# A change to a kernel

A Trainium2 kernel in Tile. Each change is traced through the code before it is run; then its result is given, and at the end why.

## The inputs

From the reference program:

~~~python
D_MODEL = 1024
BATCH = 1
SEQ = 256
DEPTH = 1
DA_HEADS = 8
DA_HEAD_DIM = 64
DA_V_DIM = 2 * DA_HEAD_DIM
DA_QK_W = DA_HEADS * 2 * DA_HEAD_DIM
DA_V_W = DA_HEADS * DA_V_DIM
Q_BLOCK = 128
DIL_PAIRS = ((128, 1), (512, 4), (2048, 16))
DIL_HEADS_PER_GROUP = 4
DIL_HEADS = DIL_HEADS_PER_GROUP * len(DIL_PAIRS)
DIL_HEAD_DIM = 64
DIL_W = DIL_HEADS * DIL_HEAD_DIM
DIL_OUT_W = DIL_HEADS_PER_GROUP * DIL_HEAD_DIM
N_BRANCH = 2
IN_COLS = 2 * DA_QK_W + DA_V_W + 3 * DIL_W + N_BRANCH * D_MODEL
ROPE_THETA = 500000.0
ROT_DIM = 16
D_FF = 2816
EPS = 1e-6
NEG = -1e30
N_META = 16
D_HY = 512
HY_GROUPS = 8
HY_SHORT = 3
HY_EMB = 33
HY_BANDS = (HY_EMB - 1) // 2
HY_FFN = 64
HY_TARGET = 1e-2
HY_DECAY_HI = 0.3
HY_DECAY_LO = 1.5
D_RG = 1024
RG_HEADS = 8
RG_HEAD_DIM = D_RG // RG_HEADS
RG_CONV = 4
RG_C = 8.0
PEER_HEADS = 8
N_KEYS = 128
N_EXPERTS = N_KEYS * N_KEYS
D_KEY = 256
D_HALF = D_KEY // 2
PEER_TOPK = 16
PEER_CHUNK = 16
D_IN = 3 * D_HY + 2 * D_RG + 2 * D_MODEL
def setup_inputs(seed=0):
    out = dict(first_inputs(seed))
    for name, value in second_inputs(seed + 1).items():
        if name != "x":
            out[name + "_2"] = value
    return out
def setup_inputs(seed=0):
    import zlib
    import numpy as np
    out = dict(_drawn_inputs(seed))
    spreads = {}
    factors = {'g_final_2': 8.287,
     'g_mix_2': 2.815,
     'b_gate_2': 7.675,
     'hy_conv_b_2': 2.895,
     'hy_b1_2': 2.889,
     'hy_freq_2': 8.0,
     'rg_gate_b_2': 27.47,
     'g_ffn_2': 30.728,
     'rg_conv_b_2': 6.03}
    for name, (base, spread) in spreads.items():
        noise = np.random.default_rng([zlib.crc32(name.encode()), seed]).standard_normal(out[name].shape)
        drawn = base * np.exp(spread * noise) if base else spread * noise
        out[name] = __import__('jax').numpy.asarray(drawn.astype(out[name].dtype))
    for name, factor in factors.items():
        out[name] = (out[name] * factor).astype(out[name].dtype)
    return out
~~~

## The kernel

This version passes the check below. Parts that the changes do not touch are left out, as marked.

~~~python
import math
from contextlib import ExitStack
from itertools import chain
import numpy as np
import concourse.bass as bass
from concourse import mybir
from concourse._compat import with_exitstack
F32 = mybir.dt.float32
F32R = mybir.dt.float32r
BF16 = mybir.dt.bfloat16
I32 = mybir.dt.int32
U32 = mybir.dt.uint32
AF = mybir.ActivationFunctionType
ALU = mybir.AluOpType
AX = mybir.AxisListType
PSUM = bass.MemoryType.PSUM
D = 1024
T = 256
META = 16
L = T + META
# ... lines 21 to 26 left out
SWAP = list(range(8, 16)) + list(range(8)) + list(range(16, 32))
HALVES = (slice(0, 512), slice(512, 1024))
FREE_ACC, FREE_MM = ("tr", "tr", "acc", "acc"), ("tr", "tr", "mm", "mm")
DA_SCALE = 0.125
LAM_INIT = 0.8 - 0.6 * math.exp(-0.3 * 0)
TC = ((0, 91), (91, 91), (182, 90))
NF = L + 1
FC = 91
RAW, NH, NL, AHEAD = 3, 4, 4, 4
MAGIC = 12582912.0
INV2PI = float(np.float32(1.0 / (2.0 * math.pi)))
TWO_PI = 2.0 * math.pi
PI_A = float(np.float32(6.28125))
PI_B = float(np.float32(TWO_PI - 6.28125))
PI_C = float(np.float32(TWO_PI - 6.28125 - float(np.float32(TWO_PI - 6.28125))))
PRE1, PREM, PRE2, MIX, FFN = range(5)
POST1, POSTM, POST2, FINAL = range(4)
def _col_blocks(w, nk, per):
    k, c = w.shape
    a = w.reshape(nk, 128, c // (128 * per), per, 128).transpose(2, 1, 3, 0, 4)
    return a.reshape(-1, 128, 1024)
def _row_blocks(w):
    return w.reshape(-1, 128, 1024)
def _ffn_stream(w_gu, w_down):
    gu = _col_blocks(w_gu, 8, 1)
    dn = _row_blocks(w_down)
    out = []
    for j in range(NFF):
        out += [gu[j], gu[NFF + j]]
        if 0 < j < NFF - 2:
# ... lines 57 to 63 stand in the diff
    w = a["w_in"][0]
# ... lines 65 to 81 stand in the diff
    w = a["w_in_2"][0]
    hy, rx, rg, gl = np.split(w, np.cumsum([1536, 1024, 1024]), axis=1)
    units += list(_col_blocks(rx, 8, 1))
    hyb = _col_blocks(hy, 8, 1)
    units += list(hyb[4:]) + list(hyb[:4])
    ho = _col_blocks(a["hy_out_2"][0], 4, 2)
    units += list(_col_blocks(gl, 8, 1)) + list(ho[:3])
    units += list(_col_blocks(rg, 8, 1)) + list(ho[3:]) + list(_col_blocks(a["rg_out_2"][0], 8, 1))
    units += list(_row_blocks(a["w_out_2"][0]))
    units += list(_col_blocks(a["peer_wq_2"][0], 8, 1))
    units = np.stack(units)
    u = a["peer_u_2"][0].reshape(128, 128, 8, 128).transpose(1, 3, 2, 0).reshape(128, 128, 1024)
    v = a["peer_v_2"][0].reshape(128, 128, 1024).transpose(1, 0, 2)
    v = np.concatenate([v[124:], v[:124]], axis=0)
    return units, np.ascontiguousarray(u), np.ascontiguousarray(v)
COLS = {}
def _columns(a):
    parts = []
    n = 0
    def put(name, x):
        nonlocal n
        COLS[name] = n
        n += x.shape[1]
        parts.append(x.astype(np.float32, copy=False))
    def chan(x):
        return np.ascontiguousarray(x.reshape(-1, 128).T)
    def pad(x):
        return np.concatenate([x, np.zeros((128 - x.shape[0], x.shape[1]), np.float32)], axis=0)
# ... lines 110 to 114 left out
    put("g_subln", a["g_subln"][0][:, None])
    put("g_pre", np.concatenate([chan(a[n]) for n in ("g_pre_ffn1", "g_pre_mix", "g_pre_ffn2", "g_mix_2",
                                                      "g_ffn_2")], axis=1))
    lam = np.stack([a["lambda_q1"][0], a["lambda_q2"][0], a["lambda_k1"][0], a["lambda_k2"][0]], axis=1)
# ... lines 119 to 126 left out
    mlp = np.stack([a["hy_b1_2"][0], a["hy_freq_2"][0, 0], a["hy_b2_2"][0], a["hy_freq_2"][0, 1]], axis=1)
    put("mlp", pad(mlp))
    return np.concatenate(parts, axis=1)
def _constants():
    import ml_dtypes
    c = {}
    c["ident"] = np.eye(128, dtype=np.float32)
# ... lines 134 to 136 left out
    for win, dil in ((128, 1), (512, 4), (2048, 16)):
        ok = ((q - k) % dil == 0) & (np.abs(q - k) <= win // 2)
        masks.append(np.where(ok, 0.0, NEG))
# ... lines 140 to 166 left out
    z = np.concatenate([tt, np.cos(bands * w), -np.sin(bands * w)], axis=-1).astype(np.float32)
    c["zT"] = np.ascontiguousarray(z.T)
    c["iota"] = np.broadcast_to(np.arange(128, dtype=np.float32), (128, 128)).copy()
    return c
def host_layout(a):
# ... lines 172 to 178 left out
    d["cols"] = _columns(a)
    d["hy_w1"] = a["hy_w1_2"][0]
    d["hy_w2"] = a["hy_w2_2"][0]
    d["hy_w3"] = np.concatenate([a["hy_w3_2"][0], a["hy_b3_2"]], axis=0)
# ... lines 183 to 187 left out
class Stream:
    def __init__(self, nc, pool, srcs):
# ... lines 190 to 193 left out
        self.pool_every = 0
    def load_to(self, n):
        while self.loaded < min(n, len(self.src)):
# ... lines 197 to 200 left out
    def split_to(self, n):
        nc = self.nc
        while self.done < min(n, len(self.src)):
            i = self.done
            self.load_to(i + 1)
            raw = self.raw.pop(i)
            h = self.pool.tile([128, 1024], F32R, tag="wh", name="wh", bufs=NH)
            lo = self.pool.tile([128, 1024], F32R, tag="wl", name="wl", bufs=NL)
            nc.scalar.copy(h, raw)
            eng = nc.gpsimd if self.pool_every and i % self.pool_every == 0 else nc.vector
            eng.tensor_tensor(lo, raw, h.bitcast(F32), op=ALU.subtract)
            self.out[i] = (h, lo)
            self.done += 1
            self.load_to(i + 1 + RAW)
    def next(self, ahead=AHEAD):
        i = self.used
        self.used += 1
        self.split_to(i + ahead)
        return self.out.pop(i)
class Pump:
    def __init__(self):
        self.active = []
    def add(self, gen):
        self.active.append(gen)
    def step(self):
        for g in list(self.active):
            try:
                next(g)
            except StopIteration:
                self.active.remove(g)
    def drain(self):
        while self.active:
            self.step()
@with_exitstack
def body(ctx, tc, a, o, upto=99):
    nc = tc.nc
    ctx.enter_context(tc.manual_schedule())
    P0 = ctx.enter_context(tc.tile_pool(name="p0", bufs=1))
    PS = ctx.enter_context(tc.tile_pool(name="ps", bufs=1, space=PSUM))
    ws = Stream(nc, P0, [a["ws"], a["us"], a["vs"]])
    pump = Pump()
    def psum(tag):
        return PS.tile([128, 512], F32, tag=tag, name=tag, bufs={"mm": 2, "acc": 3, "od": 1, "tr": 2}[tag])
    def accs():
        return [psum("acc"), psum("acc"), psum("acc"), psum("od")]
    def cols(name, i=0, n=1):
        k = COLS[name] + i
        return col_t[:, k:k + n]
# ... lines 249 to 252 left out
    def gemm_w(out, w, xs, nk=8, base=0):
        h, lo = w
        for n in range(nk):
            sl = slice((base + n) * 128, (base + n + 1) * 128)
            mm3(out, h[:, sl], lo[:, sl], xs[0][n], xs[1][n], n == 0, n == nk - 1)
    def gemm_pair(outs, xs, shared=False):
        ws_ = [ws.next(), ws.next(AHEAD - 1)]
        for low in range(2):
            for n, k in enumerate(KORD):
                sl = slice(k * 128, k * 128 + 128)
                for i in range(2):
                    h, lo = ws_[i]
                    if low:
                        nc.tensor.matmul(outs[i], lo[:, sl], xs[0][k], start=False,
                                         stop=n == 7 and not (shared and i == 0))
                    else:
                        nc.tensor.matmul(outs[i], h[:, sl], xs[0][k], start=n == 0 and not (shared and i), stop=False)
                        nc.tensor.matmul(outs[i], h[:, sl], xs[1][k], start=False, stop=False)
    def keep_busy(n, pt):
        for _ in range(n):
            nc.tensor.matmul(pt[:, :128], ident, ident, start=True, stop=True)
    def gemm_rows(acc, w, xh, xl, start, stop):
        h, lo = w
        for tt in range(2):
            ts_ = slice(tt * 128, tt * 128 + 128)
            for hf in range(2):
                cs = slice(hf * 512, hf * 512 + 512)
                mm3(acc[2 * tt + hf], xh[:, ts_], xl[:, ts_], h[:, cs], lo[:, cs], start, stop)
    def split(h, lo, src, eng=None):
        nc.scalar.copy(h, src)
        (eng or nc.vector).tensor_tensor(lo, src, h.bitcast(F32), op=ALU.subtract)
    xctx = ctx.enter_context(ExitStack())
    PX = xctx.enter_context(tc.tile_pool(name="px", bufs=1))
    ident = P0.tile([128, 128], F32, name="ident")
    col_t = P0.tile([128, a["cols"].shape[1]], F32, name="col_t")
# ... lines 288 to 291 left out
    for tt in range(2):
        for sl in HALVES:
            (nc.scalar if tt else nc.sync).dma_start(x[:, tt, sl], a["x"][tt * 128:tt * 128 + 128, sl])
    nc.gpsimd.dma_start(ident, a["ident"])
    ws.load_to(2)
    nc.sync.dma_start(col_t, a["cols"])
# ... lines 298 to 302 left out
    def gain(i, pool):
        g = pool.tile([128, D], F32, tag="gain", name="gain", bufs=1)
        nc.gpsimd.dma_start(g, a["gains"][i:i + 1, :].to_broadcast([128, D]))
        return g
    xs_all = ([hT[:, k, :] for k in range(8)], [lT[:, k, :] for k in range(8)])
    xs_x = ([hT[:, k, META:L] for k in range(8)], [lT[:, k, META:L] for k in range(8)])
# ... lines 309 to 312 left out
    def row_sum(pool, src, p=128):
        sq = pool.tile([128, D], F32, tag="junk", name="junk", bufs=1)
        r = pool.tile([128, 1], F32, tag="rstd", name="rstd", bufs=4)
        nc.scalar.activation(sq[:p], src, AF.Square, scale=1.0 / 32.0, accum_out=r[:p])
        return r[:p]
    def finish(acc, ops):
        for n, i in ((0, 0), (0, 1), (1, 0), (1, 1), (0, 2), (0, 3), (1, 2), (1, 3)):
            (h, lo), xh, xl = ops[n]
            ts_, cs = slice(i // 2 * 128, i // 2 * 128 + 128), slice(i % 2 * 512, i % 2 * 512 + 512)
            mm3(acc[i], xh[:, ts_], xl[:, ts_], h[:, cs], lo[:, cs], False, n == 1)
    class RowNorm:
        def __init__(self, pool, src, junk, factor=1.0):
            self.src, self.sq = src, junk
            self.k, self.eps = 1.0 / (32.0 * factor), EPS / (factor * factor)
            self.ss = pool.tile([128, 2], F32, tag="ssq2", name="ssq2", bufs=4)
            self.r = pool.tile([128, 1], F32, tag="rstd", name="rstd", bufs=4)
        def half(self, hf):
            nc.scalar.activation(self.sq, self.src(hf), AF.Square, scale=self.k, accum_out=self.ss[:, hf:hf + 1])
            if hf == 0:
                nc.gpsimd.tensor_scalar(self.ss[:, :1], self.ss[:, :1], self.eps, None, op0=ALU.add)
        def root(self):
            nc.gpsimd.tensor_tensor(self.r, self.ss[:, :1], self.ss[:, 1:2], op=ALU.add)
            nc.gpsimd.tensor_tensor(self.r, self.r, nhalf[:, :1], op=ALU.pow)
            return self.r
    def close(pool, acc, g, factor, gi, tags, early=lambda n: None, fills=(), rest=20):
        pts = [psum(t) for t in tags]
# ... lines 339 to 343 left out
        def gained(tt):
            for hf, sl in enumerate(HALVES):
                nc.vector.tensor_tensor(ys[tt][:, sl], acc[2 * tt + hf], g[:, sl], op=ALU.mult)
        def update(tt, r):
            for sl in HALVES:
                nc.vector.scalar_tensor_tensor(x[:, tt, sl], ys[tt][:, sl], r, x[:, tt, sl], op0=ALU.mult, op1=ALU.add)
        def added(tt):
            for hf, sl in enumerate(HALVES):
                nc.vector.tensor_tensor(x[:, tt, sl], acc[2 * tt + hf], x[:, tt, sl], op=ALU.add)
        def turn(tt, r, act):
            y = ys[tt]
            nc.vector.tensor_scalar(y[:, HALVES[0]], x[:, tt, HALVES[0]], r, None, op0=ALU.mult)
            if act:
                nc.scalar.activation(y[:, HALVES[1]], x[:, tt, HALVES[1]], AF.Copy, scale=r)
            else:
                nc.vector.tensor_scalar(y[:, HALVES[1]], x[:, tt, HALVES[1]], r, None, op0=ALU.mult)
            if tt == 0:
                outs.extend(fill() for fill in fills)
                keep_busy(8 if acc is None else 6 if g is None else rest, pts[0])
            for k in range(8):
                c = k % 2 * T + tt * 128
                nc.tensor.transpose(pts[k // 2][:, c:c + 128], y[:, k * 128:k * 128 + 128], ident)
# ... lines 366 to 388 left out
        r1 = nx[1].root()
        early(1)
        turn(1, r1, True)
        early(2)
        for k in KORD:
            c = k % 2 * T
            evac_norm(pts[k // 2][:, c:c + T], k, gi, META, T)
    def evac_norm(src, k, gi, c0, n):
        h, lo = hT[:, k, c0:c0 + n], lT[:, k, c0:c0 + n]
        g = cols("g_pre", gi * 8 + k)
        nc.scalar.activation(h, src, AF.Copy, scale=g)
        nc.vector.scalar_tensor_tensor(lo, src, g, h.bitcast(F32), op0=ALU.mult, op1=ALU.subtract)
    def norm_meta(pool, gi):
# ... lines 402 to 409 left out
        pt = psum("tr")
        for k in range(8):
            nc.tensor.transpose(pt[:, k * META:k * META + META], meta[:, k * 128:k * 128 + 128], ident[:META, :META])
# ... lines 413 to 417 left out
    def ffn(pool, gpost, gi, tags, fills, rest):
        acc = accs()
        hs = {}
        def down(j):
            ah, al = hs.pop(j)
            gemm_rows(acc, ws.next(), ah, al, j == 0, j == NFF - 1)
        for j in range(NFF):
            pt = psum("mm")
            if j:
                gemm_w(pt[:, :T], ws.next(), xs_x)
                gemm_w(pt[:, T:], ws.next(), xs_x)
            else:
                gemm_pair((pt[:, :T], pt[:, T:]), xs_x, True)
# ... lines 431 to 437 left out
            hs[j] = (ah, al)
            if 0 < j < NFF - 2:
                down(j - 1)
            pump.step()
        pump.drain()
        down(NFF - 3)
        finish(acc, [(ws.next(AHEAD - n), *hs.pop(j)) for n, j in enumerate((NFF - 2, NFF - 1))])
# ... lines 445 to 464 left out
    def filt_mlp(HP):
# ... lines 466 to 474 left out
        for n, (w, src) in enumerate(((w1, zT), (w2, hd[:64]))):
            pt = psum("tr")
            nc.tensor.matmul(pt[:64, :L], w, src, start=True, stop=True)
            yield
            nc.vector.tensor_scalar(hr, pt[:64, :L], cols("mlp", 2 * n)[:64], cols("mlp", 2 * n + 1)[:64],
# ... lines 480 to 484 left out
    def taps(i, tags):
        t0, n = TC[i]
        pts = [psum(t) for t in tags]
        for j in range(2):
            nc.tensor.matmul(pts[j][:n], hd[:, t0:t0 + n], w3[:, j * 512:j * 512 + 512], start=True, stop=True)
        return pts
    def taps_fill(i, tags):
        pts = taps(i, tags)
        def out():
            for j in range(2):
                nc.scalar.copy(kraw[:, i, j], pts[j][:91])
        return out
    mctx = ctx.enter_context(ExitStack())
    MC = mctx.enter_context(tc.tile_pool(name="mc", bufs=1))
# ... lines 499 to 501 left out
    ropeC = MC.tile([128, T], F32, name="ropeC")
# ... lines 503 to 506 left out
    nlam = MC.tile([128, 1], F32, name="nlam")
    def mixer_tables(FP):
        nc.gpsimd.dma_start(posi, a["pos"].to_broadcast([128, T]))
# ... lines 510 to 515 left out
        nc.vector.tensor_scalar(ang, ang, cols("inv"), None, op0=ALU.mult)
# ... lines 517 to 520 left out
        range_reduce(FP, ropeC, ang, math.pi / 2, [128, T])
        nc.scalar.activation(ropeS, ropeS, AF.Sin)
        nc.scalar.activation(ropeC, ropeC, AF.Sin)
        nc.vector.tensor_scalar(ropeS, ropeS, cols("sign"), None, op0=ALU.mult)
        yield
        nc.gpsimd.memset(ones, 1.0)
        nc.gpsimd.tensor_tensor(lprod, cols("lam", 0, 2)[:64], cols("lam", 2, 2)[:64], op=ALU.mult)
        yield
        lps = psum("tr")
        nc.tensor.matmul(lps[:, :2], ones, lprod, start=True, stop=True)
        yield
        nc.scalar.activation(lexp, lps[:, :2], AF.Exp)
        nc.vector.tensor_tensor(nlam, lexp[:, 1:2], lexp[:, 0:1], op=ALU.subtract)
        nc.vector.tensor_scalar(nlam, nlam, -LAM_INIT, None, op0=ALU.add)
    def first_splits(n):
        ws.pool_every = 1
        ws.split_to(n)
        ws.pool_every = 0
    with tc.tile_pool(name="ffn1", bufs=1) as FP:
        close(FP, None, None, 1.0, PRE1, FREE_ACC, first_splits)
        tables = mixer_tables(FP)
        next(tables)
        pump.add(chain(tables, filt_mlp(FP)))
        ffn(FP, gain(POST1, FP), PREM, FREE_MM, [lambda: taps_fill(0, ("acc", "acc"))], 10)
    if upto == 1:
        return dump()
    with tc.tile_pool(name="mix", bufs=1) as MP:
        va = MP.tile([128, 2, D], F32, tag="va", name="va")
        ov = MP.tile([128, 2, 8, 128], F32, name="ov")
        oaH = MP.tile([128, 8, T], F32R, name="oaH")
        oaL = MP.tile([128, 8, T], F32R, name="oaL")
        vz = MP.tile([128, 2, 12, 64], F32, name="vz")
        acc = accs()
        for n, k in enumerate(KORD):
            gemm_rows(acc, ws.next(), hT[:, k, META:L], lT[:, k, META:L], n == 0, n == 7)
        for tt in range(2):
            for hf in range(2):
                sl = slice(hf * 512, hf * 512 + 512)
                if hf:
                    nc.scalar.copy(va[:, tt, sl], acc[2 * tt + hf])
                else:
                    nc.vector.tensor_copy(va[:, tt, sl], acc[2 * tt + hf])
        preload(AF.Exp)
# ... lines 564 to 578 stand in the diff
            res.append(qr)
            yield
        def scores(qr, mask):
            out = [psum("acc") for _ in range(2)]
            if mask is not None:
                for c in range(2):
                    nc.tensor.matmul(out[c], identb, masks[:, mask].rearrange("p q t -> p (q t)"),
                                     start=True, stop=False)
            for qt in range(2):
                for c in range(2):
                    ps_ = slice(c * 64, c * 64 + 64)
# ... lines 590 to 602 stand in the diff
            for qt in range(2):
                for kc in range(2):
                    nc.tensor.transpose(v[:, kc, qt * 128:qt * 128 + 128],
                                        src[:, qt, kc * 128:kc * 128 + 128], ident)
            return v
        def diff_head(h, qk):
            res = []
            yield from rope_pair(qk, res)
# ... lines 611 to 627 stand in the diff
            aT = MP.tile([128, 2, T], F32, tag="aT", name="aT", bufs=2)
            nc.scalar.copy(aT, v)
            yield
            pv = psum("tr")
            for qt in range(2):
                for kc in range(2):
# ... lines 634 to 653 stand in the diff
            nc.gpsimd.tensor_tensor(sv, sv, nhalf, op=ALU.pow)
# ... lines 655 to 661 stand in the diff
            for i in range(4):
                pt = psum("tr")
                for j in range(2):
                    for qt in range(2):
                        n = (2 * j + qt) * 128
                        nc.tensor.transpose(pt[:, n:n + 128], ov[:, qt, 2 * i + j, :], ident)
                yield
                v = pt.rearrange("p (h t) -> p h t", h=2)
                hs, lo = oaH[:, 2 * i:2 * i + 2, :], oaL[:, 2 * i:2 * i + 2, :]
                nc.scalar.activation(hs, v, AF.Copy, scale=cols("g_subln"))
                nc.vector.scalar_tensor_tensor(lo, v, cols("g_subln"), hs.bitcast(F32), op0=ALU.mult,
# ... lines 673 to 679 stand in the diff
            pump.step()
# ... lines 681 to 697 stand in the diff
            nc.vector.tensor_tensor(m, m, ls[:, 2], op=ALU.add)
            nc.vector.reciprocal(m, m)
            yield
            nc.vector.tensor_tensor(mx, mx, m[:, None, :, :].to_broadcast([128, 3, 2, 2]), op=ALU.mult)
        def dil_scores(s, g, qk):
            res = []
            yield from rope_pair(qk, res)
            yield
            sc = scores(res[0], g)
            yield
# ... lines 708 to 717 stand in the diff
            wts = weights(mx, ls)
            next(wts)
            yield
            while s and lock[:1] != [2]:
                yield
            od = psum("od")
            part = MP.tile([128, 3, 2, 2, 64], F32, tag="part", name="part", bufs=2)
            vs, es = {}, {}
            def weigh(g0, g1):
                nc.vector.tensor_tensor(part[:, g0:g1], od[:, :(g1 - g0) * T].rearrange(
                    "p (g q c e) -> p g q c e", q=2, c=2, e=64),
                    mx[:, g0:g1, :, :, None].to_broadcast([128, g1 - g0, 2, 2, 64]), op=ALU.mult)
            for n in range(8):
                next(wts, None)
                if n == 6:
                    weigh(0, 2)
                    od = psum("acc")
                if 1 <= n <= 6:
                    es[n - 1] = MP.tile([128, 2, T], F32, tag="eT", name="eT", bufs=2)
                    nc.scalar.copy(es[n - 1], vs.pop(n - 1))
                if n < 6:
                    vs[n] = transpose4(e[:, n // 2, :, n % 2, :])
                if n >= 2:
                    gg, c = divmod(n - 2, 2)
                    eT = es.pop(n - 2)
                    for qt in range(2):
                        o0 = (gg % 2) * T + qt * 128 + c * 64
                        for kc in range(2):
                            nc.tensor.matmul(od[:, o0:o0 + 64], eT[:, kc, qt * 128:qt * 128 + 128],
                                             vz[:, kc, 4 * gg + 2 * s + c, :],
                                             start=n in (2, 6) and qt == 0 and kc == 0,
                                             stop=n in (5, 7) and qt == 1 and kc == 1)
# ... lines 750 to 757 stand in the diff
            for qt in range(2):
                nc.tensor.transpose(pt[:, qt * 128:qt * 128 + 128],
                                    part[:, 0, qt].rearrange("p c e -> p (c e)"), ident)
# ... lines 761 to 779 stand in the diff
            pump.step()
            qk_block(qk, 1)
            pump.add(dil_scores(s, g, qk))
            pump.step()
            if n == 2:
                pump.add(subln())
                for gg in range(3):
                    pt = psum("mm")
                    for kh in range(2):
                        h, lo = ws.next()
                        for tt in range(2):
                            for k in range(4):
                                kk = 4 * kh + k
                                tsl = slice(META + tt * 128, META + tt * 128 + 128)
                                mm3(pt[:, tt * T:tt * T + T], hT[:, kk, tsl], lT[:, kk, tsl],
                                    h[:, k * 256:k * 256 + 256], lo[:, k * 256:k * 256 + 256],
# ... lines 796 to 815 stand in the diff
            split(hT[:, c:c + 2, META:L], lT[:, c:c + 2, META:L], m)
        for b in range(4):
            if b % 2 == 0:
                w = ws.next()
            pt = psum("tr" if b % 2 else "mm")
            for j in range(2):
                gemm_w(pt[:, j * T:j * T + T], w, dxs, nk=2, base=2 * (2 * (b % 2) + j))
# ... lines 823 to 829 stand in the diff
        merge_out()
        acc = accs()
        g = gain(POSTM, MP)
        for k in range(6):
            gemm_rows(acc, ws.next(), hT[:, k, META:L], lT[:, k, META:L], k == 0, False)
        finish(acc, [(ws.next(AHEAD - n), hT[:, k, META:L], lT[:, k, META:L]) for n, k in enumerate((6, 7))])
        close(MP, acc, g, 1.0, PRE2, FREE_ACC, fills=[lambda: taps_fill(1, ("mm", "mm"))], rest=12)
    mctx.close()
    if upto == 2:
        return dump()
    hctx = ctx.enter_context(ExitStack())
    PH = hctx.enter_context(tc.tile_pool(name="ph", bufs=1))
    dft = PH.tile([91, 2, 3, NF], F32, name="dft")
    idft = PH.tile([91, 2, 3, T], F32, name="idft")
    spec = PH.tile([91, 2, 3, 512], F32, name="spec")
    nc.gpsimd.dma_start(dft, a["dft"])
    nc.gpsimd.dma_start(idft, a["idft"])
    cdec = PH.tile([128, 16], F32, name="cdec")
    ncd = PH.tile([128, 16], F32, name="ncd")
    def rg_decay():
        for _ in range(3):
            yield
        lam = cols("rg_lam", 0, 16)
        nc.vector.tensor_scalar(cdec, lam, -1.0, None, op0=ALU.mult)
        nc.vector.tensor_tensor(cdec, cdec, lam, op=ALU.min)
        nc.scalar.activation(cdec, cdec, AF.Exp)
# ... lines 856 to 863 left out
    def filt(HP):
# ... lines 865 to 872 left out
        kb = HP.tile([91, 512], F32, name="kb")
        for i, (t0, n) in enumerate(TC):
            if i < 2:
                src = [kraw[:n, i, j] for j in range(2)]
            else:
                src = [pt[:n] for pt in taps(i, ("tr", "tr"))]
            yield
            nc.vector.tensor_tensor(kf[:n], src[0], decay[:n, i], op=ALU.mult)
            nc.vector.tensor_tensor(kb[:n], src[1], decay[:n, i], op=ALU.mult)
            if i == 0:
                nc.vector.tensor_copy(kb[0:1], skip)
            nc.gpsimd.tensor_tensor(ks[:n, i], kf[:n], kb[:n], op=ALU.add)
            nc.gpsimd.tensor_tensor(kd[:n, i], kb[:n], kf[:n], op=ALU.subtract)
            yield
        def spectrum(part, f, tag):
            pt = psum(tag)
            for i, (t0, n) in enumerate(TC):
                nc.tensor.matmul(pt[:FC], dft[:n, part, i, f * FC:(f + 1) * FC], (ks, kd)[part][:n, i],
                                 start=i == 0, stop=i == 2)
            return lambda: nc.scalar.copy(spec[:, part, f], pt[:FC])
        for part in range(2):
            for f in range(3):
                if part and f == 2:
                    fills.append(lambda: spectrum(1, 2, "mm"))
                    return
                out = spectrum(part, f, "tr")
# ... lines 899 to 902 left out
    with tc.tile_pool(name="ffn2", bufs=1) as FP:
        pump.add(chain(rg_decay(), norm_meta(FP, MIX), filt(FP)))
# ... lines 905 to 908 left out
    with tc.tile_pool(name="b2", bufs=1) as BP:
# ... lines 910 to 916 left out
        def rg_taps(b, first):
            for d in range(2):
                out = xc[d][:, b, :]
                for j in ((0,) if first else (1, 2, 3)):
                    off = 3 - j if d == 0 else 3 + j
                    src = rxp[:, b, off:off + L]
                    w = cols("rg_w", (d * 4 + j) * 8 + b)
                    if first:
                        nc.gpsimd.tensor_scalar(out, src, w, cols("rg_b", d * 8 + b), op0=ALU.mult, op1=ALU.add)
                    else:
                        nc.vector.scalar_tensor_tensor(out, src, w, out, op0=ALU.mult, op1=ALU.add)
        def rg_conv():
            for b in range(9):
                while got["rx"] <= min(b, 7):
# ... lines 931 to 941 left out
        def gate_mm(d, gate_w, b):
            pts = []
            for g in range(2):
                pt = psum("od" if b % 2 and g else "acc")
                nc.tensor.matmul(pt[:, :L], gate_w[:, g * 8 + b, :], xc[d][:, b, :], start=True, stop=True)
                pts.append(pt)
            return pts
        def gate_out(d, pts, b):
            for g, dst in ((0, rr), (1, ii)):
                nc.scalar.activation(dst[:, b, :], pts[g][:, :L], AF.Sigmoid,
                                     bias=cols("gate_b", (d * 2 + g) * 8 + b))
        def rg_gates(d, gate_w):
            for b in range(8):
                while got["conv"] < min(b + 3, 8):
                    yield
                pts = gate_mm(d, gate_w, b)
                yield
                gate_out(d, pts, b)
        def rg_input(d, per):
            first = 0 if d == 0 else L - 1
            for b0 in range(0, 8, per):
                for b in range(b0, b0 + per):
                    c = d * 8 + b
                    nc.scalar.activation(aa[:, b, :], rr[:, b, :], AF.Exp, scale=ncd[:, c:c + 1])
                    nc.scalar.activation(rr[:, b, :], rr[:, b, :], AF.Tanh, scale=cdec[:, c:c + 1])
# ... lines 967 to 987 left out
        def gate_sigmoid(b):
            t = glg[b // 8][:, b % 8, :]
            nc.scalar.activation(t, t, AF.Sigmoid, bias=cols("b_gate", b))
        def rg_chain():
# ... lines 992 to 995 left out
            pts = {}
            for b in range(10):
                if b < 8:
                    rg_scan(0, b)
                if b >= 2:
                    gate_out(1, pts.pop(b - 2), b - 2)
                if 1 <= b < 9:
                    pts[b - 1] = gate_mm(1, gw, b - 1)
                got["sig"] = b < 9
                if b >= 2 and late:
                    gate_sigmoid(late.pop(0))
                yield
            yield from rg_input(1, 2)
            while late:
                gate_sigmoid(late.pop(0))
# ... lines 1011 to 1016 left out
        pump.add(rg_conv())
        pump.add(rg_chain())
        first = [psum("mm"), psum("mm")]
        gemm_pair([pt[:, :L] for pt in first], xs_all)
        for b in range(8):
            if b < 2:
                pt = first[b]
            else:
                pt = psum("mm")
                ws.pool_every = 2
                gemm_w(pt[:, :L], ws.next(), xs_all)
            nc.scalar.copy(rxp[:, b, 3:3 + L], pt[:, :L])
            pump.step()
# ... lines 1030 to 1037 left out
        def hyena():
            for i, (t0, n) in enumerate(TC):
                pt = psum("tr")
                for c in range(4):
                    nc.tensor.transpose(pt[:n, c * 128:c * 128 + 128], hu[:, 4 + c, t0:t0 + n], ident)
                yield
                nc.scalar.copy(vt[:n, i], pt[:n])
            yield
            for f in range(3):
                pts = []
                for part in range(2):
                    pt = psum("tr")
                    for i, (t0, n) in enumerate(TC):
                        nc.tensor.matmul(pt[:FC], dft[:n, part, i, f * FC:(f + 1) * FC], vt[:n, i],
                                         start=i == 0, stop=i == 2)
                    pts.append(pt)
# ... lines 1054 to 1056 left out
                nc.scalar.copy(us[:, 0], pts[0][:FC])
                nc.scalar.copy(us[:, 1], pts[1][:FC])
# ... lines 1059 to 1064 left out
                nc.vector.tensor_tensor(kd, kd, tmp[:, 1], op=ALU.subtract)
                yield
            for c in range(4):
                pt = psum("tr")
                for n in range(6):
                    part, f = divmod(n, 3)
                    nc.tensor.matmul(pt[:, :T], spec[:, part, f, c * 128:c * 128 + 128], idft[:, part, f],
# ... lines 1072 to 1077 left out
        for n in range(12):
            blk = 4 + n if n < 8 else n - 8
            pt = psum("mm")
            gemm_w(pt[:, :L], ws.next(), xs_all)
            t = hyp[n % 2]
            nc.scalar.copy(t[:, 1:1 + L], pt[:, :L])
            out = hu[:, n, :]
            for j in range(3):
                w = cols("hy_w", j * 12 + blk)
                if j == 0:
                    nc.vector.tensor_scalar(out, t[:, 0:L], w, cols("hy_b", blk), op0=ALU.mult, op1=ALU.add)
# ... lines 1089 to 1092 left out
            if n == 9:
                pump.add(hyena())
            pump.step()
        for b in range(16):
            if b % 8 == 0:
                glg.append(BP.tile([128, 8, T], F32, tag="rxp" if b else "glg", name=f"glg{b // 8}"))
            pt = psum("mm")
            gemm_w(pt[:, :T], ws.next(), xs_x)
            if got["sig"]:
                nc.scalar.activation(glg[b // 8][:, b % 8, :], pt[:, :T], AF.Sigmoid, bias=cols("b_gate", b))
            else:
                nc.scalar.copy(glg[b // 8][:, b % 8, :], pt[:, :T])
                late.append(b)
            if b >= 14:
                ws.split_to(ws.used + AHEAD)
            pump.step()
        while got["hy"] < 4:
            pump.step()
        ws.pool_every = 2
        while late[:1] and late[0] < 8:
            gate_sigmoid(late.pop(0))
        hxs = ([hyH[:, k, :] for k in range(4)], [hyL[:, k, :] for k in range(4)])
        th = BP.tile([128, 8, T], F32, tag="hu", name="th")
        def hy_out(i):
            pt = psum("mm")
            w = ws.next()
            for j in range(2):
                gemm_w(pt[:, j * T:j * T + T], w, hxs, nk=4, base=4 * j)
            nc.vector.tensor_tensor(th[:, 2 * i:2 * i + 2, :], pt.rearrange("p (a t) -> p a t", a=2),
                                    glg[0][:, 2 * i:2 * i + 2, :], op=ALU.mult)
        for i in range(3):
            hy_out(i)
            pump.step()
            pump.step()
        while not got["roots"]:
            pump.step()
# ... lines 1129 to 1131 left out
        for b in range(8):
            pt = psum("mm")
            gemm_w(pt[:, :T], ws.next(), xs_x)
            y = BP.tile([128, T], F32, tag="mg", name="yg", bufs=2)
            nc.scalar.activation(y, pt[:, :T], AF.Gelu_apprx_tanh)
            ys.append(y)
            pump.step()
            while ys and got["scan"] > b + 1 - len(ys):
                k, y = b + 1 - len(ys), ys.pop(0)
                nc.vector.tensor_tensor(y, y, xc[0][:, k, META:], op=ALU.mult)
                split(yrH[:, k, :], yrL[:, k, :], y)
        ws.pool_every = 0
        hy_out(3)
        merged = []
        def merge_out():
            c, m = merged.pop(0)
            split(hT[:, c, META:L], lT[:, c, META:L], m)
        rxs = ([yrH[:, k, :] for k in range(8)], [yrL[:, k, :] for k in range(8)])
        for c in range(8):
            pt = psum("mm")
            gemm_w(pt[:, :T], ws.next(), rxs)
# ... lines 1153 to 1155 left out
            merged.append((c, m))
# ... lines 1157 to 1160 left out
        for k in range(6):
            gemm_rows(acc, ws.next(), hT[:, k, META:L], lT[:, k, META:L], k == 0, False)
# ... lines 1163 to 1167 left out
    res = nc.dram_tensor("res", (T, D), F32, kind="Internal").ap()
# ... lines 1169 to 1177 left out
        pt = psum("mm")
# ... lines 1179 to 1188 left out
    with tc.tile_pool(name="route", bufs=1) as RP:
# ... lines 1190 to 1212 left out
        for b in range(16):
# ... lines 1214 to 1219 left out
            qb = RP.tile([128, T], F32, tag="qb", name="qb", bufs=3)
# ... lines 1221 to 1286 left out
        ws.pool_every = 0
    with tc.tile_pool(name="dense", bufs=1) as GP:
# ... lines 1289 to 1319 left out
        ws.pool_every = 4
# ... lines 1321 to 1343 left out
        for i in range(left // 2):
            experts_in(n_in[0] + i, lambda: paced(2 * i))
            paced(2 * i + 1)
            if i == left // 2 - 2:
                pump.drain()
# ... lines 1349 to 1391 left out
    data = host_layout({k: np.asarray(v) for k, v in inputs.items()})
# ... lines 1393 to 1401 left out
~~~

## The check

Each version is built for the chip and then run in the instruction-level simulator with its race detector on. The run must end, and the outputs must be finite and agree with the reference within bounds. A version can fail by a data race, a semaphore race, a deadlock, NaN or inf, wrong values, a read of memory that it has not written, or a refusal by the build. The simulator fills memory that was never written with NaN and refuses most reads of bytes that still belong to an earlier tile. Tile gives a tile its slot at its first write; tiles of one tag take their slots in the order in which the code first writes them, while other ready work may be reordered; a deadlock over slots is found when the kernel is built. The race detector takes semaphore waits and drains, with what follows from them, as order. Queue order serves between TensorE's matmuls and transposes, except in the row-tile case below; on another engine it does not order a compute instruction's write after an earlier compute instruction's read, whatever the distance. It also counts as data races, when nothing orders them, two engines on one PSUM bank and 32-partition quadrant, reads included; two matmuls from different row tiles of one tiling mode into one bank and quadrant; and two Pool instructions in which different Q7 cores both read or both write the same 16 partitions, the cores being counted from each operand's start partition. A wait on an engine's compute instruction covers its earlier compute instructions. Most reads of SBUF or PSUM bytes last written under another tensor's name are refused, padding included.

## Change 1, to the kernel above

~~~diff
--- before.py
+++ after.py
@@ -57,7 +57,6 @@
             out.append(dn[j - 1])
     out += dn[NFF - 3], dn[NFF - 2], dn[NFF - 1]
     return out
-GATES_A = 2
 MIX_ORDER = [(0, 0), (0, 1), (0, 2), (1, 0), (1, 1), (1, 2)]
 def _stream(a):
     units = _ffn_stream(a["w_gu1"][0], a["w_down1"][0])
@@ -65,17 +64,16 @@
     qa, ka, va, qd, kd, vd, ga, gb = np.split(w, np.cumsum([1024, 1024, 1024, 768, 768, 768, 1024]), axis=1)
     units += [_row_blocks(va)[k] for k in KORD]
     qb, kb = _col_blocks(qa, 8, 1), _col_blocks(ka, 8, 1)
+    gab, gbb = _col_blocks(ga, 8, 1), _col_blocks(gb, 8, 1)
     for h in range(8):
-        units += [qb[h], kb[h]]
+        units += [qb[h], kb[h], gab[h]]
     qb, kb = _col_blocks(qd, 8, 1), _col_blocks(kd, 8, 1)
     vb = vd.reshape(2, 4, 128, 3, 256).transpose(3, 0, 2, 1, 4).reshape(6, 128, 1024)
-    gab, gbb = _col_blocks(ga, 8, 1), _col_blocks(gb, 8, 1)
-    gates = [w for c in range(8) for w in (gab[c], gbb[c])]
     for n, (s, g) in enumerate(MIX_ORDER):
         units += [qb[2 * g + s], kb[2 * g + s]]
         if n == 2:
-            units += list(vb) + gates[:2 * GATES_A]
-    units += gates[2 * GATES_A:]
+            units += list(vb)
+    units += list(gbb)
     units += list(_col_blocks(a["w_proj_a"][0], 8, 1)) + list(_col_blocks(a["w_proj_b"][0], 2, 4))
     units += list(_row_blocks(a["w_out"][0]))
     units += _ffn_stream(a["w_gu2"][0], a["w_down2"][0])
@@ -564,15 +562,17 @@
         def qk_block(qk, i):
             pt = psum("mm")
             gemm_w(pt[:, :T], ws.next(), xs_x)
-            nc.scalar.copy(qk[:, i, :], pt[:, :T])
+            if i:
+                nc.scalar.copy(qk[:, i, :], pt[:, :T])
+            else:
+                nc.scalar.activation(qk[:, i, :], pt[:, :T], AF.Copy, scale=DA_SCALE)
         def qk_tile():
             return MP.tile([128, 2, T], F32, tag="qk", name="qk", bufs=3)
         def rope_pair(qk, res):
             sw = MP.tile([128, 2, T], F32, tag="sw", name="sw", bufs=2)
             yield
             nc.vector.stream_shuffle(sw, qk, SWAP)
-            nc.gpsimd.tensor_tensor(qk, qk, ropeC[:, None, :].to_broadcast([128, 2, T]), op=ALU.mult)
-            yield
+            nc.vector.tensor_tensor(qk, qk, ropeC[:, None, :].to_broadcast([128, 2, T]), op=ALU.mult)
             nc.vector.tensor_tensor(sw, sw, ropeS[:, None, :].to_broadcast([128, 2, T]), op=ALU.mult)
             qr = MP.tile([128, 2, T], F32, tag="qr", name="qr", bufs=3)
             nc.vector.tensor_tensor(qr, qk, sw, op=ALU.add)
@@ -590,13 +590,12 @@
                     nc.tensor.matmul(out[c][:, qt * T:qt * T + T], qr[ps_, 0, qt * 128:qt * 128 + 128],
                                      qr[ps_, 1, :], start=mask is None and qt == 0, stop=qt == 1)
             return [sc.rearrange("p (q t) -> p q t", q=2) for sc in out]
-        def exps(sc, e, mx, nb, ls):
+        def exps(sc, e, nm, ls):
             for c in range(2):
-                nc.vector.tensor_reduce(mx[:, :, c], sc[c], axis=AX.X, op=ALU.max)
-                nc.vector.tensor_scalar(nb[:, :, c], mx[:, :, c], -DA_SCALE, None, op0=ALU.mult)
+                nc.vector.tensor_reduce(nm[:, :, c], sc[c], axis=AX.X, op=ALU.max, negate=True)
                 for qt in range(2):
-                    nc.scalar.activation(e[:, qt, c, :], sc[c][:, qt, :], AF.Exp, bias=nb[:, qt, c:c + 1],
-                                         scale=DA_SCALE, accum_out=ls[:, qt, c:c + 1])
+                    nc.scalar.activation(e[:, qt, c, :], sc[c][:, qt, :], AF.Exp, bias=nm[:, qt, c:c + 1],
+                                         accum_out=ls[:, qt, c:c + 1])
         def transpose4(src):
             pt = psum("tr")
             v = pt.rearrange("p (k q) -> p k q", k=2)
@@ -611,17 +610,17 @@
             sc = scores(res[0], None)
             yield
             e = MP.tile([128, 2, 2, T], F32, tag="e", name="e", bufs=2)
-            mx = MP.tile([128, 2, 2], F32, tag="mx", name="mx", bufs=2)
-            nb = MP.tile([128, 2, 2], F32, tag="nb", name="nb", bufs=2)
-            ls = MP.tile([128, 2, 2], F32, tag="ls", name="ls", bufs=2)
-            exps(sc, e, mx, nb, ls)
-            yield
-            nc.vector.reciprocal(ls, ls)
-            nc.vector.tensor_scalar(nb[:, :, 1], ls[:, :, 1], nlam, None, op0=ALU.mult)
+            nm = MP.tile([128, 2, 2], F32, tag="mx", name="nm", bufs=2)
+            ls = MP.tile([128, 2, 2], F32, tag="ls", name="ls", bufs=4)
+            exps(sc, e, nm, ls)
+            yield
+            r1 = MP.tile([128, 2], F32, tag="nb", name="r1", bufs=2)
+            nc.vector.reciprocal(r1, ls[:, :, 1])
+            nc.vector.scalar_tensor_tensor(r1, r1, nlam, ls[:, :, 0], op0=ALU.mult, op1=ALU.mult)
             for qt in range(2):
-                nc.scalar.activation(e[:, qt, 1, :], e[:, qt, 1, :], AF.Copy, scale=nb[:, qt, 1:2])
-                nc.vector.scalar_tensor_tensor(e[:, qt, 0, :], e[:, qt, 0, :], ls[:, qt, 0:1],
-                                               e[:, qt, 1, :], op0=ALU.mult, op1=ALU.add)
+                nc.vector.scalar_tensor_tensor(e[:, qt, 0, :], e[:, qt, 1, :], r1[:, qt:qt + 1], e[:, qt, 0, :],
+                                               op0=ALU.mult, op1=ALU.add)
+            nc.vector.reciprocal(ls[:, :, 0], ls[:, :, 0])
             yield
             v = transpose4(e[:, :, 0, :])
             yield
@@ -634,46 +633,51 @@
                     nc.tensor.matmul(pv[:, qt * 128:qt * 128 + 128], aT[:, kc, qt * 128:qt * 128 + 128],
                                      va[:, kc, h * 128:h * 128 + 128], start=kc == 0, stop=kc == 1)
             yield
-            nc.vector.tensor_copy(ov[:, :, h, :], pv[:, :T].rearrange("p (q e) -> p q e", q=2))
+            for qt in range(2):
+                nc.scalar.activation(ov[:, qt, h, :], pv[:, qt * 128:qt * 128 + 128], AF.Copy, scale=ls[:, qt, 0:1])
             heads_done.append(h)
-        heads_done = []
+        heads_done, squares = [], []
         lock = []
         def subln():
             while len(heads_done) < 8:
                 yield
-            sq = MP.tile([128, 2, 8, 128], F32, tag="big", name="sq", bufs=1)
+            sq = MP.tile([128, 2, 8, 128], F32, tag="va", name="sq")
             ss = MP.tile([128, 2, 8], F32, name="ss")
-            for c in range(4):
-                sl = (slice(None), c // 2, slice(4 * (c % 2), 4 * (c % 2) + 4))
-                nc.gpsimd.tensor_tensor(sq[sl], ov[sl], ov[sl], op=ALU.mult)
-                yield
+            parts = [(slice(None), c // 2, slice(4 * (c % 2), 4 * (c % 2) + 4)) for c in range(4)]
+            for sl in parts:
+                nc.scalar.activation(sq[sl], ov[sl], AF.Square)
                 nc.vector.tensor_reduce(ss[sl], sq[sl], axis=AX.X, op=ALU.add)
+            squares.append(True)
             sv = ss.rearrange("p q h -> p (q h)")
             k = 1.0 / ((1.0 - LAM_INIT) ** 2)
             nc.gpsimd.tensor_scalar(sv, sv, k / 128.0, k * EPS, op0=ALU.mult, op1=ALU.add)
             nc.gpsimd.tensor_tensor(sv, sv, nhalf, op=ALU.pow)
             yield
-            for c in range(4):
-                sl = (slice(None), c // 2, slice(4 * (c % 2), 4 * (c % 2) + 4))
-                nc.gpsimd.tensor_tensor(ov[sl], ov[sl], ss[sl][:, :, None].to_broadcast([128, 4, 128]), op=ALU.mult)
-                yield
-            while lock[:1] != [0]:
-                yield
-            for i in range(4):
-                pt = psum("tr")
-                for j in range(2):
-                    for qt in range(2):
-                        n = (2 * j + qt) * 128
-                        nc.tensor.transpose(pt[:, n:n + 128], ov[:, qt, 2 * i + j, :], ident)
-                yield
-                v = pt.rearrange("p (h t) -> p h t", h=2)
-                hs, lo = oaH[:, 2 * i:2 * i + 2, :], oaL[:, 2 * i:2 * i + 2, :]
-                nc.scalar.activation(hs, v, AF.Copy, scale=cols("g_subln"))
-                nc.vector.scalar_tensor_tensor(lo, v, cols("g_subln"), hs.bitcast(F32), op0=ALU.mult,
-                                               op1=ALU.subtract)
+            for sl in parts:
+                nc.vector.tensor_tensor(ov[sl], ov[sl], ss[sl][:, :, None].to_broadcast([128, 4, 128]), op=ALU.mult)
+            yield
+            pts = {}
+            for i in range(5):
+                if i < 4:
+                    pts[i] = psum("tr")
+                    for j in range(2):
+                        for qt in range(2):
+                            n = (2 * j + qt) * 128
+                            nc.tensor.transpose(pts[i][:, n:n + 128], ov[:, qt, 2 * i + j, :], ident)
+                if i:
+                    v = pts.pop(i - 1).rearrange("p (h t) -> p h t", h=2)
+                    hs, lo = oaH[:, 2 * i - 2:2 * i, :], oaL[:, 2 * i - 2:2 * i, :]
+                    nc.scalar.activation(hs, v, AF.Copy, scale=cols("g_subln"))
+                    nc.vector.scalar_tensor_tensor(lo, v, cols("g_subln"), hs.bitcast(F32), op0=ALU.mult,
+                                                   op1=ALU.subtract)
                 yield
             lock[:] = [2]
-        ws.pool_every = 2
+        sg = [MP.tile([128, 8, T], F32, tag="big", name="sg_a")]
+        def gate_block(i, c):
+            pt = psum("mm")
+            gemm_w(pt[:, :T], ws.next(), xs_x)
+            nc.scalar.copy(sg[i][:, c, :], pt[:, :T])
+            pump.step()
         for h in range(8):
             qk = qk_tile()
             qk_block(qk, 0)
@@ -681,17 +685,17 @@
             qk_block(qk, 1)
             pump.add(diff_head(h, qk))
             pump.step()
-        ws.pool_every = 0
+            gate_block(0, h)
         odH = MP.tile([128, 2, T], F32R, name="odH")
         odL = MP.tile([128, 2, T], F32R, name="odL")
         dl = {}
         def weights(mx, ls):
             m = MP.tile([128, 2, 2], F32, tag="md", name="md", bufs=2)
-            nc.vector.tensor_tensor(m, mx[:, 0], mx[:, 1], op=ALU.max)
-            nc.vector.tensor_tensor(m, m, mx[:, 2], op=ALU.max)
-            nc.vector.tensor_tensor(mx, mx, m[:, None, :, :].to_broadcast([128, 3, 2, 2]), op=ALU.subtract)
-            yield
-            nc.scalar.activation(mx, mx, AF.Exp, scale=DA_SCALE)
+            nc.vector.tensor_tensor(m, mx[:, 0], mx[:, 1], op=ALU.min)
+            nc.vector.tensor_tensor(m, m, mx[:, 2], op=ALU.min)
+            nc.vector.tensor_tensor(mx, m[:, None, :, :].to_broadcast([128, 3, 2, 2]), mx, op=ALU.subtract)
+            yield
+            nc.scalar.activation(mx, mx, AF.Exp)
             nc.vector.tensor_tensor(ls, ls, mx, op=ALU.mult)
             yield
             nc.vector.tensor_tensor(m, ls[:, 0], ls[:, 1], op=ALU.add)
@@ -708,17 +712,16 @@
             if g == 0:
                 dl[s] = (MP.tile([128, 3, 2, 2, T], F32, tag="big2", name="ed", bufs=1),
                          MP.tile([128, 3, 2, 2], F32, tag="mxd", name="mxd", bufs=2),
-                         MP.tile([128, 3, 2, 2], F32, tag="nbd", name="nbd", bufs=2),
                          MP.tile([128, 3, 2, 2], F32, tag="lsd", name="lsd", bufs=2))
-            e, mx, nb, ls = dl[s]
-            exps(sc, e[:, g], mx[:, g], nb[:, g], ls[:, g])
+            e, mx, ls = dl[s]
+            exps(sc, e[:, g], mx[:, g], ls[:, g])
             if g < 2:
                 return
             yield
             wts = weights(mx, ls)
             next(wts)
             yield
-            while s and lock[:1] != [2]:
+            while lock[:1] != [0 if s else 2]:
                 yield
             od = psum("od")
             part = MP.tile([128, 3, 2, 2, 64], F32, tag="part", name="part", bufs=2)
@@ -750,8 +753,8 @@
                 yield
             weigh(2, 3)
             pa = part[:, 0]
-            nc.gpsimd.tensor_tensor(pa, pa, part[:, 1], op=ALU.add)
-            nc.gpsimd.tensor_tensor(pa, pa, part[:, 2], op=ALU.add)
+            nc.vector.tensor_tensor(pa, pa, part[:, 1], op=ALU.add)
+            nc.vector.tensor_tensor(pa, pa, part[:, 2], op=ALU.add)
             yield
             yield
             pt = psum("tr")
@@ -761,19 +764,6 @@
             yield
             lock[:] = [s]
             split(odH[:, s, :], odL[:, s, :], pt[:, :T])
-        sg = []
-        def gate_blocks(c0, c1):
-            if not sg:
-                sg.extend(MP.tile([128, 8, T], F32, tag=t, name=f"sg_{t}") for t in ("va", "big"))
-            for c in range(c0, c1):
-                for i in range(2):
-                    pt = psum("mm")
-                    gemm_w(pt[:, :T], ws.next(), xs_x)
-                    if i:
-                        nc.scalar.copy(sg[i][:, c, :], pt[:, :T])
-                    else:
-                        nc.vector.tensor_copy(sg[i][:, c, :], pt[:, :T])
-                    pump.step()
         for n, (s, g) in enumerate(MIX_ORDER):
             qk = qk_tile()
             qk_block(qk, 0)
@@ -781,8 +771,9 @@
             qk_block(qk, 1)
             pump.add(dil_scores(s, g, qk))
             pump.step()
+            if n == 0:
+                pump.add(subln())
             if n == 2:
-                pump.add(subln())
                 for gg in range(3):
                     pt = psum("mm")
                     for kh in range(2):
@@ -796,20 +787,23 @@
                                     kk == 0 and tt == 0, kk == 7 and tt == 1)
                         pump.step()
                     nc.scalar.copy(vz[:, :, 4 * gg:4 * gg + 4, :], pt.rearrange("p (t h e) -> p t h e", t=2, h=4))
-                gate_blocks(0, GATES_A)
-        gate_blocks(GATES_A, 8)
+        while lock[:1] != [2] and lock[:1] != [0]:
+            pump.step()
+        sg.append(MP.tile([128, 8, T], F32, tag="va", name="sg_b"))
+        for c in range(8):
+            gate_block(1, c)
+            pump.step()
         nc.scalar.activation(sg[0], sg[0], AF.Sigmoid)
         nc.scalar.activation(sg[1], sg[1], AF.Sigmoid)
         oxs = ([oaH[:, k, :] for k in range(8)], [oaL[:, k, :] for k in range(8)])
         dxs = ([odH[:, k, :] for k in range(2)], [odL[:, k, :] for k in range(2)])
-        ws.pool_every = 2
         for c in range(8):
             pt = psum("mm")
             gemm_w(pt[:, :T], ws.next(), oxs)
             nc.vector.tensor_tensor(sg[0][:, c, :], pt[:, :T], sg[0][:, c, :], op=ALU.mult)
             pump.step()
+            pump.step()
         pump.drain()
-        ws.pool_every = 0
         merged = []
         def merge_out():
             c, m = merged.pop(0)
@@ -823,7 +817,7 @@
             c = 2 * b
             m = MP.tile([128, 2, T], F32, tag="xn", name="mg", bufs=2)
             nc.vector.tensor_tensor(m, pt.rearrange("p (a t) -> p a t", a=2), sg[1][:, c:c + 2, :], op=ALU.mult)
-            nc.gpsimd.tensor_tensor(m, m, sg[0][:, c:c + 2, :], op=ALU.add)
+            nc.vector.tensor_tensor(m, m, sg[0][:, c:c + 2, :], op=ALU.add)
             merged.append((c, m))
             if b:
                 merge_out()
~~~

### Trace

1. Hunks in order.
 - `GATES_A` goes and units become q, k, ga per head, with vb after n = 2 and gbb after the mixer order.
 - `qk_block` scales q by `DA_SCALE`, and the rope product moves to VectorE with one yield fewer.
 - `exps` keeps a negated max, `nm`.
 - `diff_head` uses tags mx, nb and ls (bufs 4), and 1/ls moves to the `ov` evacuation.
 - `subln` puts `sq` on tag va, squares on ScalarE, and pipelines tr tiles. `sg_a` sits on tag big.
 - `weights` uses min. `nbd` goes, and the lock now also gates s = 0.
 - Adds move from Pool to VectorE. `subln` is added at n = 0, `sg_b` goes on tag va after a lock loop, and there are extra pump steps.

2. Stream order. Each head calls `ws.next()` for q, for k, then in `gate_block(0, h)`: qb, kb, gab. At n = 2 six units feed vb; after n = 5 eight feed `gate_block(1, c)`: gbb. Then come w_proj_a and w_proj_b. No generator calls `ws.next()`, so units and consumers agree.

3. Softmax arithmetic. Only q (i = 0) carries 0.125, and rope is linear, so scores arrive scaled. The masks are now unscaled at -1e30, still exp 0. `negate=True` gives nm = -max, and exp(s + nm) is right. In `weights`, m = min(nm) = -M, and m - nm = max_g - M, at most 0. Correct sign, and no scale is needed. The old factor on the max is gone from both places.

4. Differential heads. r1 = nlam * ls0 / ls1; e0 + r1*e1, later times 1/ls0, equals e0/ls0 + nlam*e1/ls1. `ls[:, :, 0]` is read by the r1 line before its reciprocal is written, both on VectorE and tracked by tile. `ls` is written on trip 4 and read on trip 9 of a head. Heads start 3 steps apart, so at most two or three are live, against four slots.

5. Tag va. Are readers left when `sq` takes the slot? Number the pump steps: head h uses 3h+1 to 3h+3, its generator starting at 3h+2. Its trips: two rope, scores, exps, combination, transpose, aT, pv, ov. Head 7 starts at 23, reads `va` at 30 and appends at 31. `subln` comes later in `active`, sees eight heads at 31 and writes `sq` after every reader in code order. `sg_b` is first written after the lock loop, later than the reductions of `sq`. Sizes match: 2*8*128*4 = 8 KiB, and 8*256*4 = 8 KiB. `sg_a` alone holds big.

6. Lock. Mixer steps: n = 0: 25, 26; n = 1: 27, 28; n = 2: 29, 30; vb 31 to 36; n = 3: 37, 38; n = 4: 39, 40; n = 5: 41, 42. `subln` scales at 32, runs i = 0..4 at 33 to 37, and sets `[2]` at 38. The loop before `sg_b` therefore exits at once. s = 0 sets `[0]` at 49, and s = 1 waits for that. No Python loop spins for ever.

7. Tag tr in `subln`. Trip i allocates tile i and then evacuates i - 1. Tile 2 needs tile 0's slot, evacuated on trip 1. Head 7's last tr tile is read at 31, and dil(0,2) starts its transposes only at 38, after the last evacuation at 37. Two slots suffice.

8. Tag big2, one slot: does `ed` of s = 1 come before the last read of s = 0's? dil(0,2): 30, 31 rope, 32 idle, 33 scores, 34 exps, 35 weights, 36 and 37 locked, 38 gives n = 0, so n = 4 at 42 and n = 5 at 43. dil(1,0): 38, 39 rope, 40 idle, 41 scores, 42 exps. The new tile's first write is issued at 42, one step before the old tile's last transposes at 43. That needs a cycle test.

9. ScalarE holds at the first exp of dil(1,0) until TensorE finishes the `vs[5]` transposes. TensorE work before those: the n = 4 transposes and matmuls, whose `es[2]` was copied at 41, and `gate_block(1, 0)`. Its weights were split three calls earlier, and its mm slot was freed by a `qk` copy issued before step 42. `vs[5]` needs the tr slot of `vs[3]`, which `nc.scalar.copy(es[3], vs[3])` frees at 42; dil(0,2) precedes dil(1,0) in `active`, so the copy is ahead of the held exp. The `es[4]` copy is behind it, but `vs[5]` does not need it. No cycle: the transposes run, the slot frees and the exp follows. The margin is one trip.

10. Tag acc, three slots. dil(1,1) scores at 43, after the `vs[5]` transposes in that step, so its wait on dil(1,0)'s exps resolves. `od = psum("acc")` at 44 takes a slot dil(1,0) frees; dil(1,2) scores at 45 take slots of dil(1,1), whose exps are issued at 44. `weigh(2, 3)` at 46 frees the od slot. s = 1 takes tag od at 49, after `weigh(0, 2)` at 44.

11. PSUM sharing. In `exps`, ScalarE reads `sc[c]` only with bias `nm` that VectorE wrote from the same bank; in `subln`, VectorE needs `hs` from ScalarE. The Trainium skill makes two engines on one bank and quadrant a collision even when both read; these data dependencies order them. `ov` is evacuated by ScalarE alone.

12. Operands. The new VectorE operations start at partition 0, have at most one PSUM tensor input, and write fp32 or the same split tile as before. The skill's VectorE page allows the `[P, 1]` scalars used. Removing Pool work adds no Pool partition overlap. `odH` is complete at `pump.drain()`, before the `dxs` blocks, and `oaH` before w_proj_a.

13. Weighing: formulas, stream order and tag lifetimes hold. The riskiest new access is the first write of s = 1's `ed` at step 42 ahead of the old tile's reader; the `vs[3]` copy issued earlier in the same step keeps it from closing a cycle. The forecast is a pass, with a slot deadlock as the residual risk.

Verdict before the run: it passes the check (chance of passing: 75 in 100).

### Result

The version passed the check. It also gave the right result on a Trainium2 chip.

## Why change 1 passed

A near version read memory that it had not written, or went out of bounds:

~~~text
RuntimeError: Attempt to read data for sbuf tensor oaH_2273 (id: 352) accessed memory that's potentially conflicting with
  - ah_2051 (line 433, id: 321)
  - ah_2120 (line 433, id: 331)
~~~

From that version to this one (the hunks that bear on the fault; one other is left out):

~~~diff
--- before.py
+++ after.py
@@ -644,8 +644,7 @@
             sq = MP.tile([128, 2, 8, 128], F32, tag="va", name="sq")
             ss = MP.tile([128, 2, 8], F32, name="ss")
-            for c in range(4):
-                sl = (slice(None), c // 2, slice(4 * (c % 2), 4 * (c % 2) + 4))
+            parts = [(slice(None), c // 2, slice(4 * (c % 2), 4 * (c % 2) + 4)) for c in range(4)]
+            for sl in parts:
                 nc.scalar.activation(sq[sl], ov[sl], AF.Square)
-                yield
                 nc.vector.tensor_reduce(ss[sl], sq[sl], axis=AX.X, op=ALU.add)
             squares.append(True)
@@ -655,22 +654,21 @@
             nc.gpsimd.tensor_tensor(sv, sv, nhalf, op=ALU.pow)
             yield
-            for c in range(4):
-                sl = (slice(None), c // 2, slice(4 * (c % 2), 4 * (c % 2) + 4))
+            for sl in parts:
                 nc.vector.tensor_tensor(ov[sl], ov[sl], ss[sl][:, :, None].to_broadcast([128, 4, 128]), op=ALU.mult)
-                yield
-            while lock[:1] != [0]:
-                yield
-            for i in range(4):
-                pt = psum("tr")
-                for j in range(2):
-                    for qt in range(2):
-                        n = (2 * j + qt) * 128
-                        nc.tensor.transpose(pt[:, n:n + 128], ov[:, qt, 2 * i + j, :], ident)
-                yield
-                v = pt.rearrange("p (h t) -> p h t", h=2)
-                hs, lo = oaH[:, 2 * i:2 * i + 2, :], oaL[:, 2 * i:2 * i + 2, :]
-                nc.scalar.activation(hs, v, AF.Copy, scale=cols("g_subln"))
-                nc.vector.scalar_tensor_tensor(lo, v, cols("g_subln"), hs.bitcast(F32), op0=ALU.mult,
-                                               op1=ALU.subtract)
+            yield
+            pts = {}
+            for i in range(5):
+                if i < 4:
+                    pts[i] = psum("tr")
+                    for j in range(2):
+                        for qt in range(2):
+                            n = (2 * j + qt) * 128
+                            nc.tensor.transpose(pts[i][:, n:n + 128], ov[:, qt, 2 * i + j, :], ident)
+                if i:
+                    v = pts.pop(i - 1).rearrange("p (h t) -> p h t", h=2)
+                    hs, lo = oaH[:, 2 * i - 2:2 * i, :], oaL[:, 2 * i - 2:2 * i, :]
+                    nc.scalar.activation(hs, v, AF.Copy, scale=cols("g_subln"))
+                    nc.vector.scalar_tensor_tensor(lo, v, cols("g_subln"), hs.bitcast(F32), op0=ALU.mult,
+                                                   op1=ALU.subtract)
                 yield
             lock[:] = [2]
@@ -724,5 +722,5 @@
             next(wts)
             yield
-            while s and lock[:1] != [2]:
+            while lock[:1] != [0 if s else 2]:
                 yield
             od = psum("od")
@@ -774,6 +772,7 @@
             pump.add(dil_scores(s, g, qk))
             pump.step()
+            if n == 0:
+                pump.add(subln())
             if n == 2:
-                pump.add(subln())
                 for gg in range(3):
                     pt = psum("mm")
@@ -789,9 +788,10 @@
                         pump.step()
                     nc.scalar.copy(vz[:, :, 4 * gg:4 * gg + 4, :], pt.rearrange("p (t h e) -> p t h e", t=2, h=4))
-        while not squares:
+        while lock[:1] != [2] and lock[:1] != [0]:
             pump.step()
         sg.append(MP.tile([128, 8, T], F32, tag="va", name="sg_b"))
         for c in range(8):
             gate_block(1, c)
+            pump.step()
         nc.scalar.activation(sg[0], sg[0], AF.Sigmoid)
         nc.scalar.activation(sg[1], sg[1], AF.Sigmoid)
~~~

The place the message names is `oaH`, filled by the generator `subln` and read by the first `gemm_w(pt[:, :T], ws.next(), oxs)`, which takes all eight k before `pump.drain()`. Tile orders a read after writes issued earlier in the code, so the writes must be issued first; the code and message decide this.

In the near version `subln` was added after pump step 30 and waited at `while lock[:1] != [0]`. The s = 0 generator sets `[0]` at step 47. `subln` then transposes i = 0 at 47 and, with two yields in each turn of its loop, writes head pairs at 48, 50, 52 and 54. `gate_block(1, c)` ends at step 50, since `while not squares` guarded only the squares. Heads 4 to 7 of `oaH` were therefore unwritten, and the read met bytes last written under `ah`, as the message says. The count picks out those four heads; the message names only the tensor.

Here `subln` is added after step 26, does not wait for `[0]`, writes the last pair at 37 and sets `[2]` at 38. `while lock[:1] != [2] and lock[:1] != [0]` guarantees this before `sg_b`; the first read follows step 58. `while lock[:1] != [0 if s else 2]` keeps s = 0 behind `subln`, so `[0]` also implies that `oaH` is complete.

The trace in hindsight. The forecast was right. Step 6 decided it: `subln` works at 33 to 37 and sets `[2]` at 38. Recounted, these hold, as do 42 against 43 for `ed` and 49 for `[0]`. Step 12 closes `oaH` "before w_proj_a" without a number, although this was the near version's failure; step 6 supplies it. The last step ranks the `ed` slot as riskiest instead. The pass settles that doubt: the build found no slot cycle. The step count includes the `pump.step()` between the two `qk_block` calls of a head, which the kernel listing prints as line 680.

To carry over. When a pumped generator fills a tile that straight-line code reads before the drain, count pump steps to its last write, including any lock it waits on, and check that the guarding loop tests for that write and not for an earlier milestone.
